# A change to a kernel

A Trainium2 kernel in Tile. Each change is traced through the code before it is run; then its result is given, and at the end why.

## The reference

~~~python
import numpy as np
def setup_inputs():
    B, S, D = 8, 8192, 512
    return {
        "x": np.random.randn(B, S, D).astype(np.float32),
        "lengths": np.random.randint(16, S, size=(B,)).astype(np.int64),
        "w": np.random.randn(D, D).astype(np.float32),
    }
def reference(x, lengths, w):
    B, S, D = x.shape
    pos = np.arange(S)[None, :, None]
    mask = (pos < lengths[:, None, None]).astype(np.float32)
    masked = x * mask
    cs = np.cumsum(masked, axis=1)
    midpoints = (lengths // 2).clip(0)
    b_idx = np.arange(B)
    mid_features = cs[b_idx, midpoints, :]
    return np.matmul(mid_features[:, None, :], w).squeeze(1).astype(np.float32)
import numpy as _np_drawn
_drawn = setup_inputs
def setup_inputs():
    _np_drawn.random.seed(118111574)
    return _drawn()
~~~

## The kernel

This version passes the check below.

~~~python
from contextlib import ExitStack
import concourse.bass as bass
import concourse.tile as tile
from concourse import mybir
from concourse._compat import with_exitstack
F32 = mybir.dt.float32
I32 = mybir.dt.int32
ALU = mybir.AluOpType
AX = mybir.AxisListType
P = 128
@with_exitstack
def kernel_body(
    ctx: ExitStack,
    tc: tile.TileContext,
    x: bass.AP,
    lengths: bass.AP,
    w: bass.AP,
    out: bass.AP,
):
    nc = tc.nc
    ctx.enter_context(nc.allow_non_contiguous_dma(reason="lengths"))
    ctx.enter_context(nc.allow_low_precision(reason="whole numbers below 2**24"))
    B, S, D = x.shape
    U = 4
    KC = D // P
    R = 8
    UB = S // U
    HEAD = 256
    HU = HEAD // U
    PAIRS = B // 2
    C = -(-B * (S // 2 // U + 1 - HU) // P)
    FAR = 1 << 17
    xu = x.rearrange("b (q u) d -> (b q) (u d)", u=U)
    lens_words = lengths.tensor.reshape([B]).bitcast(I32).ap().rearrange("(o t) -> o t", o=1)
    ctx.enter_context(tc.tile_critical(no_gpsimd_drain=True))
    def sb(name, shape, dt=F32):
        return ctx.enter_context(nc.sbuf_tensor(name, shape, dt))
    def ps(name, shape):
        return ctx.enter_context(nc.psum_tensor(name, shape, F32))
    def sem(name):
        return tc.alloc_semaphore(name)
    xf = sb("xf", [P, PAIRS, U * D])
    xt = sb("xt", [P, R, U * D])
    xz = sb("xz", [P, U * D])
    wt = sb("wt", [P, KC, D])
    lens = sb("lens", [1, 2 * B], I32)
    l8 = sb("l8", [1, B], I32)
    l2 = sb("l2", [1, B], I32)
    k_f = sb("k_f", [1, B])
    qe = sb("qe", [1, B])
    up_i = sb("up_i", [1, 1], I32)
    count = sb("count", [1, 1], I32)
    pad = sb("pad", [1, 1])
    row = sb("row", [1, 4 * B])
    ones = sb("ones", [1, P])
    zero = sb("zero", [1, D])
    rank_i = sb("rank_i", [P, 1], I32)
    rank_m = sb("rank_m", [P, 1], I32)
    rank4 = sb("rank4", [P, 1])
    rank = sb("rank", [P, 1])
    q_i = sb("q_i", [P, C], I32)
    v_i = sb("v_i", [P, C * U], I32)
    f_i = sb("f_i", [P, U], I32)
    f_m = sb("f_m", [P, U], I32)
    q = sb("q", [P, C])
    v4 = sb("v4", [P, C * U])
    z = sb("z", [P, C, B + 1])
    ge = sb("ge", [P, C, B])
    idx = sb("idx", [P, C], I32)
    early = sb("early", [P, C, U, B])
    wc = sb("wc", [P, C, U, B])
    wf = sb("wf", [P, PAIRS * (U * B + 2)])
    fold_i = sb("fold_i", [P, B], I32)
    fold_m = sb("fold_m", [P, B], I32)
    fold = sb("fold", [P, B, 4])
    s_sb = sb("s_sb", [P, D])
    mf_sb = sb("mf_sb", [P, KC, 4 * B])
    o_sb = sb("o_sb", [P, P])
    s_ps = ps("s_ps", [P, D])
    mf_ps = [ps(f"mf_ps{k}", [P, D]) for k in range(KC)]
    o_ps = ps("o_ps", [P, D])
    bc_ps = ps("bc_ps", [P, D])
    s_full = [sem(f"full{c}") for c in range(C)]
    s_front = [sem(f"front{k}") for k in range(PAIRS)]
    s_w = [sem(f"w{k}") for k in range(2)]
    s_len, s_out, s_pool, s_dve, s_pe, s_free, s_zero = (
        sem(n) for n in ("len", "out", "pool", "dve", "pe", "free", "zero"))
    END = "gather_end"
    LAST = slice(D - P, D)
    QUARTERS = [slice(k, D - P, KC - 1) for k in range(KC - 1)] + [LAST]
    def sync(sp):
        for f in range(PAIRS):
            sp.dma_start(out=xf[:, f],
                         in_=x[2 * f:2 * f + 2, :HEAD].rearrange("b (q u) d -> b q (u d)", u=U),
                         ).then_inc(s_front[f], 16)
        store(sp, 0)
        sp.wait_ge(s_out, 32)
    def scalar(act):
        act.dma_start(out=lens[:], in_=lens_words).then_inc(s_len, 16)
        act.memzero(xz[:]).then_inc(s_zero, 1)
        store(act, 2)
    def store(eng, j):
        eng.wait_ge(s_dve, marks["out"])
        eng.dma_start(
            out=out.rearrange("b (j n) -> j b n", n=P)[j:j + 2],
            in_=o_sb[32 * j:32 * j + 64:4]).then_inc(s_out, 16)
    def enter(eng, name, count):
        def node(lo, hi, label):
            with nc.body(label, valid_engines=[eng.engine]):
                mid = (lo + hi) // 2
                eng.br_cmp(count, mid, target(mid + 1, hi), target(lo, mid), "IS_GT")
            for a, e in ((mid + 1, hi), (lo, mid)):
                if a < e:
                    node(a, e, target(a, e))
        def target(lo, hi):
            if lo == hi:
                return f"{name}_c{lo - 1}" if lo else f"{name}_tail"
            return f"{name}_n{lo}_{hi}"
        eng.br(target(0, C))
        node(0, C, target(0, C))
    def gpsimd(pool):
        pool.iota(rank_i[:], pattern=[[0, 1]], base=0, channel_multiplier=13)
        pool.iota(q_i[:], pattern=[[P, C]], base=0, channel_multiplier=0).then_inc(s_pool, 1)
        pool.iota(f_i[:], pattern=[[1, U]], base=0, channel_multiplier=U)
        pool.iota(fold_i[:], pattern=[[-1, B]], base=128, channel_multiplier=1)
        pool.iota(v_i[:], pattern=[[P * U, C], [1, U]], base=HEAD, channel_multiplier=0,
                  ).then_inc(s_pool, 1)
        pool.sem_inc(s_free, R)
        def gather(to, c):
            pool.indirect_dma_start(
                out=to, out_offset=None, in_=xu,
                in_offset=bass.IndirectOffsetOnAxis(ap=idx[:, c:c + 1], axis=0),
                bounds_check=B * UB - 1, oob_is_err=False,
            ).then_inc(s_full[c], 16)
        n = pool.alloc_register("n_pool")
        pool.wait_ge(s_dve, marks["count"])
        pool.load(n, count[:])
        pool.wait_ge(s_zero, 1)
        enter(pool, "gp", n)
        for c in range(C - 1, -1, -1):
            with nc.body(f"gp_c{c}", valid_engines=[pool.engine]):
                pool.wait_ge(s_dve, marks["idx"])
                if c:
                    pool.sem_inc(s_free, -1)._wait_ge(s_free, 1)
                    gather(xt[:, c % R], c)
                    pool.br(f"gp_c{c - 1}")
                else:
                    gather(xz[:], c)
                    pool.br("gp_tail")
        with nc.body("gp_tail", valid_engines=[pool.engine]):
            pool.dma_start(out=wt[:, :KC - 1],
                           in_=w[:D - P].rearrange("(p k) d -> p k d", k=KC - 1)).then_inc(s_w[0], 16)
            pool.dma_start(out=wt[:, KC - 1], in_=w[LAST]).then_inc(s_w[1], 16)
            pool.drain()
            pool.br(END)
    marks = {}
    done = [0]
    def vector(dve):
        def step(do, *args, **kw):
            if done[0]:
                dve.wait_ge(s_dve, done[0])
            do(*args, **kw).then_inc(s_dve, 1)
            done[0] += 1
        def mark(name):
            marks[name] = done[0]
        tt = dve.tensor_tensor
        ts = dve.tensor_scalar
        stt = dve.scalar_tensor_tensor
        step(dve.memset, zero[:], 0.0)
        step(dve.memset, ones[:], 1.0)
        mark("ones")
        dve.wait_ge(s_pool, 1)
        step(ts, out=rank_m[:], in0=rank_i[:], scalar1=P - 1, scalar2=None, op0=ALU.bitwise_and)
        step(ts, out=rank[:], in0=rank_m[:], scalar1=0.0, scalar2=None, op0=ALU.add)
        step(ts, out=q[:], in0=q_i[:], scalar1=rank[:], scalar2=None, op0=ALU.add)
        step(ts, out=z[:, :, B], in0=q[:], scalar1=float(FAR), scalar2=None, op0=ALU.add)
        dve.wait_ge(s_len, 16)
        step(ts, out=l8[:], in0=lens[:, ::2], scalar1=3, scalar2=None, op0=ALU.logical_shift_right)
        step(ts, out=k_f[:], in0=l8[:], scalar1=float(1 - HU), scalar2=0.0, op0=ALU.add, op1=ALU.max)
        step(dve.tensor_tensor_scan, out=qe[:], data0=k_f[:], data1=zero[:, :B], initial=0.0,
             op0=ALU.add, op1=ALU.add)
        step(ts, out=up_i[:], in0=qe[:, B - 1:], scalar1=float(P - 1), scalar2=None, op0=ALU.add)
        step(ts, out=count[:], in0=up_i[:], scalar1=7, scalar2=None, op0=ALU.logical_shift_right)
        mark("count")
        step(stt, out=pad[:], in0=count[:], scalar=float(P), in1=qe[:, B - 1:], op0=ALU.mult,
             op1=ALU.subtract)
        step(stt, out=row[:, :B], in0=qe[:], scalar=pad[:], in1=k_f[:], op0=ALU.add,
             op1=ALU.subtract)
        step(ts, out=row[:, B:B + 1], in0=pad[:], scalar1=-1.0, scalar2=float(HU - FAR),
             op0=ALU.mult, op1=ALU.add)
        step(ts, out=row[:, B + 1:2 * B], in0=k_f[:, :B - 1], scalar1=-1.0, scalar2=float(UB),
             op0=ALU.mult, op1=ALU.add)
        step(ts, out=l2[:], in0=lens[:, ::2], scalar1=1, scalar2=None, op0=ALU.logical_shift_right)
        step(stt, out=row[:, 2 * B:3 * B], in0=l2[:], scalar=1.0, in1=lens[:, ::2], op0=ALU.add,
             op1=ALU.min)
        step(stt, out=row[:, 3 * B:], in0=row[:, :B], scalar=float(U), in1=row[:, 2 * B:3 * B],
             op0=ALU.mult, op1=ALU.add)
        mark("row")
        dve.wait_ge(s_pe, 1)
        starts, jumps, rows, ends = (bc_ps[:, k * B:(k + 1) * B] for k in range(4))
        step(tt, out=ge[:], in0=q[:].unsqueeze(2).to_broadcast((P, C, B)),
             in1=starts.unsqueeze(1).to_broadcast((P, C, B)), op=ALU.is_ge)
        step(tt, out=z[:, :, :B], in0=ge[:], in1=jumps.unsqueeze(1).to_broadcast((P, C, B)),
             op=ALU.mult)
        step(dve.tensor_reduce, out=idx[:], in_=z[:], axis=AX.X, op=ALU.add)
        mark("idx")
        step(dve.memset, wf[:], 0.0)
        dve.wait_ge(s_pool, 2)
        step(ts, out=f_m[:], in0=f_i[:], scalar1=HEAD - 1, scalar2=None, op0=ALU.bitwise_and)
        diag = wf[:].rearrange("p (f e) -> p f e", f=PAIRS)
        for h in range(2):
            at = slice(64 * h, 64 * h + 64)
            step(tt, out=diag[at, :, h:h + U * B:B],
                 in0=f_m[at].unsqueeze(1).to_broadcast((64, PAIRS, U)),
                 in1=rows[at, h::2].unsqueeze(2).to_broadcast((64, PAIRS, U)), op=ALU.is_lt)
        mark("front")
        step(ts, out=rank4[:], in0=rank_m[:], scalar1=float(U), scalar2=None, op0=ALU.mult)
        step(ts, out=v4[:], in0=v_i[:], scalar1=rank4[:], scalar2=None, op0=ALU.add)
        step(tt, out=early[:].rearrange("p c u b -> p (c u) b"),
             in0=v4[:].unsqueeze(2).to_broadcast((P, C * U, B)),
             in1=ends.unsqueeze(1).to_broadcast((P, C * U, B)), op=ALU.is_lt)
        step(tt, out=wc[:], in0=early[:], in1=ge[:].unsqueeze(2).to_broadcast((P, C, U, B)),
             op=ALU.mult)
        step(ts, out=fold_m[:], in0=fold_i[:], scalar1=31, scalar2=None, op0=ALU.bitwise_and)
        step(dve.memset, fold[:], 0.0)
        step(ts, out=fold[:, :, 0], in0=fold_m[:], scalar1=0, scalar2=None, op0=ALU.is_equal)
        mark("w")
        dve.wait_ge(s_pe, 2)
        for k in range(KC):
            step(dve.tensor_copy, out=s_sb[:, k * P:(k + 1) * P], in_=s_ps[:, QUARTERS[k]])
        mark("s")
        for k in range(KC):
            dve.wait_ge(s_pe, 3 + k)
            step(dve.tensor_copy, out=mf_sb[:, k], in_=mf_ps[k][:, :4 * B])
        mark("mf")
        dve.wait_ge(s_pe, 3 + KC)
        step(dve.tensor_copy, out=o_sb[:], in_=o_ps[:, :P])
        mark("out")
    def tensor(pe):
        def add(j, weights, rows):
            return pe.matmul(s_ps[32 * j:32 * j + B], lhsT=weights, rhs=rows,
                             start=False, stop=False, skip_group_check=True,
                             tile_position=(0, 32 * j))
        n = pe.alloc_register("n_pe")
        pe.wait_ge(s_dve, marks["ones"])
        for to, width in ((s_ps, D), (o_ps, P)):
            for j in range(4):
                pe.matmul(to[32 * j:32 * j + 32, :width], lhsT=zero[:, :32], rhs=zero[:, :width],
                          start=True, stop=False, skip_group_check=True, tile_position=(0, 32 * j))
        pe.wait_ge(s_dve, marks["row"])
        pe.matmul(bc_ps[:, :4 * B], lhsT=ones[:], rhs=row[:], start=True, stop=True,
                  ).then_inc(s_pe, 1)
        pe.load(n, count[:])
        pe.wait_ge(s_dve, marks["front"])
        for f in range(PAIRS):
            pe.wait_ge(s_front[f], 16)
            for u in range(U):
                at = (f * U + u) * B
                add(u, wf[:, at:at + B], xf[:, f, u * D:(u + 1) * D])
        pe.wait_ge(s_dve, marks["w"])
        enter(pe, "pe", n)
        for c in range(C - 1, -1, -1):
            with nc.body(f"pe_c{c}", valid_engines=[pe.engine]):
                pe.wait_ge(s_full[c], 16)
                rows = xt[:, c % R] if c else xz[:]
                for u in range(U):
                    mm = add(u, wc[:, c, u], rows[:, u * D:(u + 1) * D])
                if c:
                    mm.then_inc(s_free, 1)
                pe.br(f"pe_c{c - 1}" if c else "pe_tail")
        with nc.body("pe_tail", valid_engines=[pe.engine]):
            for j in range(4):
                mm = pe.matmul(s_ps[32 * j:32 * j + 32, :8], lhsT=zero[:, :32], rhs=zero[:, :8],
                               start=False, stop=False, skip_group_check=True,
                               tile_position=(0, 32 * j))
            mm.then_inc(s_pe, 1)
            for k in range(KC):
                pe.wait_ge(s_dve, marks["s"] - KC + k + 1)
                pe.matmul(mf_ps[k][:, :4 * B], lhsT=s_sb[:, k * P:(k + 1) * P],
                          rhs=fold[:].rearrange("p b r -> p (b r)"),
                          start=True, stop=True).then_inc(s_pe, 1)
            for k in range(KC):
                pe.wait_ge(s_dve, marks["mf"] - KC + k + 1)
                if k in (0, KC - 1):
                    pe.wait_ge(s_w[k // (KC - 1)], 16)
                for j in range(4):
                    mm = pe.matmul(o_ps[32 * j:32 * j + 32, :P], lhsT=mf_sb[:, k],
                                   rhs=wt[:, k, j * P:(j + 1) * P], start=False,
                                   stop=(k == KC - 1), skip_group_check=True,
                                   tile_position=(0, 32 * j))
            mm.then_inc(s_pe, 1)
            pe.br(END)
    programs = [(nc.vector, vector, "dv"), (nc.sync, sync, "sy"), (nc.scalar, scalar, "ac"),
                (nc.gpsimd, gpsimd, "gp"), (nc.tensor, tensor, "pe")]
    for eng, _, name in programs:
        eng.br(f"{name}_0")
    for eng, program, name in programs:
        with nc.body(f"{name}_0", valid_engines=[eng.engine]):
            program(eng)
            if name not in ("gp", "pe"):
                eng.br(END)
    nc.switch_bb(END)
_INS = ['x', 'lengths', 'w']
_OUTS = [((8, 512), 'float32')]
def kernel(**inputs):
    import numpy as _np
    import concourse.bacc as _bacc
    import concourse.tile as _tile
    from concourse import mybir as _mybir
    from concourse.bass_utils import run_bass_kernel_spmd as _run
    nc = _bacc.Bacc("TRN2", target_bir_lowering=False, num_devices=1)
    arrays, args = {}, []
    for name in _INS:
        a = _np.ascontiguousarray(inputs[name])
        if a.dtype.kind in "iu":
            a = a.astype(_np.int64)
        arrays[f"in_{name}_dram"] = a
        args.append(nc.dram_tensor(f"in_{name}_dram", a.shape, _mybir.dt.from_np(a.dtype), kind="ExternalInput").ap())
    for i, (shape, dtype) in enumerate(_OUTS):
        dt = _mybir.dt.from_np(_np.dtype(dtype))
        args.append(nc.dram_tensor(f"out_{i}_dram", shape, dt, kind="ExternalOutput").ap())
    with _tile.TileContext(nc) as tc:
        kernel_body(tc, *args)
    r = _run(nc, [arrays], core_ids=[0])
    got = tuple(r.results[0][f"out_{i}_dram"] for i in range(len(_OUTS)))
    return got[0]
~~~

## The check

Each version is built for the chip and then run in the instruction-level simulator with its race detector on. The run must end, and the outputs must be finite and agree with the reference within bounds. A version can fail by a data race, a semaphore race, a deadlock, NaN or inf, wrong values, a read of memory that it has not written, or a refusal by the build. The simulator fills memory that was never written with NaN and refuses most reads of bytes that still belong to an earlier tile. Tile gives a tile its slot at its first write; tiles of one tag take their slots in the order in which the code first writes them, while other ready work may be reordered; a deadlock over slots is found when the kernel is built.

## Change 1, to the kernel above

~~~diff
--- before.py
+++ after.py
@@ -40,6 +40,7 @@
     def sem(name):
         return tc.alloc_semaphore(name)
     xf = sb("xf", [P, PAIRS, U * D])
+    xb = sb("xb", [P, D])
     xt = sb("xt", [P, R, U * D])
     xz = sb("xz", [P, U * D])
     wt = sb("wt", [P, KC, D])
@@ -54,8 +55,9 @@
     row = sb("row", [1, 4 * B])
     ones = sb("ones", [1, P])
     zero = sb("zero", [1, D])
-    rank_i = sb("rank_i", [P, 1], I32)
-    rank_m = sb("rank_m", [P, 1], I32)
+    p_i = sb("p_i", [P, 1], I32)
+    p4 = sb("p4", [P, 1], I32)
+    base = sb("base", [P, 1], I32)
     rank4 = sb("rank4", [P, 1])
     rank = sb("rank", [P, 1])
     q_i = sb("q_i", [P, C], I32)
@@ -70,6 +72,7 @@
     early = sb("early", [P, C, U, B])
     wc = sb("wc", [P, C, U, B])
     wf = sb("wf", [P, PAIRS * (U * B + 2)])
+    wb = sb("wb", [P, B])
     fold_i = sb("fold_i", [P, B], I32)
     fold_m = sb("fold_m", [P, B], I32)
     fold = sb("fold", [P, B, 4])
@@ -82,6 +85,7 @@
     bc_ps = ps("bc_ps", [P, D])
     s_full = [sem(f"full{c}") for c in range(C)]
     s_front = [sem(f"front{k}") for k in range(PAIRS)]
+    s_back = sem("back")
     s_w = [sem(f"w{k}") for k in range(2)]
     s_len, s_out, s_pool, s_dve, s_pe, s_free, s_zero = (
         sem(n) for n in ("len", "out", "pool", "dve", "pe", "free", "zero"))
@@ -89,15 +93,18 @@
     LAST = slice(D - P, D)
     QUARTERS = [slice(k, D - P, KC - 1) for k in range(KC - 1)] + [LAST]
     def sync(sp):
-        for f in range(PAIRS):
-            sp.dma_start(out=xf[:, f],
-                         in_=x[2 * f:2 * f + 2, :HEAD].rearrange("b (q u) d -> b q (u d)", u=U),
-                         ).then_inc(s_front[f], 16)
+        for b in range(B):
+            skip = P if b == B - 1 else 0
+            at = 64 * (b % 2)
+            sp.dma_start(out=xf[at + skip // U:at + HU, b // 2],
+                         in_=x[b, skip:HEAD].rearrange("(q u) d -> q (u d)", u=U),
+                         ).then_inc(s_front[b // 2], 16)
         store(sp, 0)
         sp.wait_ge(s_out, 32)
     def scalar(act):
         act.dma_start(out=lens[:], in_=lens_words).then_inc(s_len, 16)
-        act.memzero(xz[:]).then_inc(s_zero, 1)
+        act.memzero(xz[:])
+        act.memzero(xf[64:64 + P // U, PAIRS - 1]).then_inc(s_zero, 1)
         store(act, 2)
     def store(eng, j):
         eng.wait_ge(s_dve, marks["out"])
@@ -119,7 +126,12 @@
         eng.br(target(0, C))
         node(0, C, target(0, C))
     def gpsimd(pool):
-        pool.iota(rank_i[:], pattern=[[0, 1]], base=0, channel_multiplier=13)
+        for k in range(4):
+            pool.iota(base[32 * k:32 * k + 32], pattern=[[0, 1]],
+                      base=64 * (k % 2) + 8 * (k // 2) + 63 * 8 * k,
+                      channel_multiplier=16).then_inc(s_pool, 1)
+        pool.wait_ge(s_pool, 4)
+        pool.iota(p_i[:], pattern=[[0, 1]], base=0, channel_multiplier=1)
         pool.iota(q_i[:], pattern=[[P, C]], base=0, channel_multiplier=0).then_inc(s_pool, 1)
         pool.iota(f_i[:], pattern=[[1, U]], base=0, channel_multiplier=U)
         pool.iota(fold_i[:], pattern=[[-1, B]], base=128, channel_multiplier=1)
@@ -148,6 +160,7 @@
                     gather(xz[:], c)
                     pool.br("gp_tail")
         with nc.body("gp_tail", valid_engines=[pool.engine]):
+            pool.dma_start(out=xb[:], in_=x[B - 1, :P]).then_inc(s_back, 16)
             pool.dma_start(out=wt[:, :KC - 1],
                            in_=w[:D - P].rearrange("(p k) d -> p k d", k=KC - 1)).then_inc(s_w[0], 16)
             pool.dma_start(out=wt[:, KC - 1], in_=w[LAST]).then_inc(s_w[1], 16)
@@ -169,9 +182,9 @@
         step(dve.memset, zero[:], 0.0)
         step(dve.memset, ones[:], 1.0)
         mark("ones")
-        dve.wait_ge(s_pool, 1)
-        step(ts, out=rank_m[:], in0=rank_i[:], scalar1=P - 1, scalar2=None, op0=ALU.bitwise_and)
-        step(ts, out=rank[:], in0=rank_m[:], scalar1=0.0, scalar2=None, op0=ALU.add)
+        dve.wait_ge(s_pool, 5)
+        step(ts, out=p4[:], in0=p_i[:], scalar1=2, scalar2=None, op0=ALU.logical_shift_right)
+        step(stt, out=rank[:], in0=p4[:], scalar=-63.0, in1=base[:], op0=ALU.mult, op1=ALU.add)
         step(ts, out=q[:], in0=q_i[:], scalar1=rank[:], scalar2=None, op0=ALU.add)
         step(ts, out=z[:, :, B], in0=q[:], scalar1=float(FAR), scalar2=None, op0=ALU.add)
         dve.wait_ge(s_len, 16)
@@ -205,7 +218,8 @@
         step(dve.tensor_reduce, out=idx[:], in_=z[:], axis=AX.X, op=ALU.add)
         mark("idx")
         step(dve.memset, wf[:], 0.0)
-        dve.wait_ge(s_pool, 2)
+        step(dve.memset, wb[:], 0.0)
+        dve.wait_ge(s_pool, 6)
         step(ts, out=f_m[:], in0=f_i[:], scalar1=HEAD - 1, scalar2=None, op0=ALU.bitwise_and)
         diag = wf[:].rearrange("p (f e) -> p f e", f=PAIRS)
         for h in range(2):
@@ -214,7 +228,7 @@
                  in0=f_m[at].unsqueeze(1).to_broadcast((64, PAIRS, U)),
                  in1=rows[at, h::2].unsqueeze(2).to_broadcast((64, PAIRS, U)), op=ALU.is_lt)
         mark("front")
-        step(ts, out=rank4[:], in0=rank_m[:], scalar1=float(U), scalar2=None, op0=ALU.mult)
+        step(ts, out=rank4[:], in0=rank[:], scalar1=float(U), scalar2=None, op0=ALU.mult)
         step(ts, out=v4[:], in0=v_i[:], scalar1=rank4[:], scalar2=None, op0=ALU.add)
         step(tt, out=early[:].rearrange("p c u b -> p (c u) b"),
              in0=v4[:].unsqueeze(2).to_broadcast((P, C * U, B)),
@@ -222,6 +236,7 @@
         step(tt, out=wc[:], in0=early[:], in1=ge[:].unsqueeze(2).to_broadcast((P, C, U, B)),
              op=ALU.mult)
         step(ts, out=fold_m[:], in0=fold_i[:], scalar1=31, scalar2=None, op0=ALU.bitwise_and)
+        step(tt, out=wb[:, B - 1:], in0=p_i[:], in1=rows[:, B - 1:], op=ALU.is_lt)
         step(dve.memset, fold[:], 0.0)
         step(ts, out=fold[:, :, 0], in0=fold_m[:], scalar1=0, scalar2=None, op0=ALU.is_equal)
         mark("w")
@@ -237,8 +252,8 @@
         step(dve.tensor_copy, out=o_sb[:], in_=o_ps[:, :P])
         mark("out")
     def tensor(pe):
-        def add(j, weights, rows):
-            return pe.matmul(s_ps[32 * j:32 * j + B], lhsT=weights, rhs=rows,
+        def add(j, weights, rows, cols=slice(0, D)):
+            return pe.matmul(s_ps[32 * j:32 * j + B, cols], lhsT=weights, rhs=rows,
                              start=False, stop=False, skip_group_check=True,
                              tile_position=(0, 32 * j))
         n = pe.alloc_register("n_pe")
@@ -253,7 +268,9 @@
         pe.load(n, count[:])
         pe.wait_ge(s_dve, marks["front"])
         for f in range(PAIRS):
-            pe.wait_ge(s_front[f], 16)
+            pe.wait_ge(s_front[f], 32)
+            if f == PAIRS - 1:
+                pe.wait_ge(s_zero, 1)
             for u in range(U):
                 at = (f * U + u) * B
                 add(u, wf[:, at:at + B], xf[:, f, u * D:(u + 1) * D])
@@ -269,10 +286,9 @@
                     mm.then_inc(s_free, 1)
                 pe.br(f"pe_c{c - 1}" if c else "pe_tail")
         with nc.body("pe_tail", valid_engines=[pe.engine]):
+            pe.wait_ge(s_back, 16)
             for j in range(4):
-                mm = pe.matmul(s_ps[32 * j:32 * j + 32, :8], lhsT=zero[:, :32], rhs=zero[:, :8],
-                               start=False, stop=False, skip_group_check=True,
-                               tile_position=(0, 32 * j))
+                mm = add(j, wb[:], xb[:, j * P:(j + 1) * P], slice(j * P, (j + 1) * P))
             mm.then_inc(s_pe, 1)
             for k in range(KC):
                 pe.wait_ge(s_dve, marks["s"] - KC + k + 1)
~~~

### Trace

1. Inventory of the diff, in order.
   - New SBUF buffers are `xb` [128,512], `p_i`, `p4`, `base` and `wb` [128,8]. `rank_i` and `rank_m` go.
   - There is a new semaphore `s_back`.
   - `sync` issues eight front loads instead of four, two per `s_front`. Batch 7 skips positions 0..127.
   - `scalar` adds a zero of `xf[64:96, 3]`, and the `s_zero` increment moves onto it.
   - `gpsimd` gets four `base` iotas, each with an increment, then a wait for 4, then `p_i`. Its tail gets a load of `xb`.
   - `vector` waits for 5 and 6 instead of 1 and 2, computes `rank` differently, and clears and fills `wb`.
   - `tensor` waits 32 on each front, plus `s_zero`. In the tail, four `wb`/`xb` matmuls replace four zero matmuls.

2. Space. The growth is 2048 B for `xb`, 32 B for `wb` and a few small words per partition. The big buffers are `xf` 32768, `xt` 65536, `xz` 8192 and `wt` 8192. With C = ceil(8*961/128) = 61, the rest is near 30 KiB. The sum is about 145 KiB, well below 208 KiB. Semaphores number 61+4+1+2+7 = 75. PSUM keeps its seven banks.

3. Is `rank` still a permutation of 0..127? Put p = 32k+i with i = 4a+r.
   - The iota gives `base` = 64(k%2) + 8(k//2) + 504k + 16i, counting channels from the slice's own start.
   - `p4` = 8k+a, and times -63 this is -504k - 63a.
   - The sum is 64(k%2) + 8(k//2) + 64a + 16r - 63a = 64(k%2) + 8(k//2) + a + 16r.
   - For k=0 this gives 0..7, 16..23, 32..39, 48..55. k=2 fills 8..15 and the like, and k=1 and k=3 add 64.
   - At p=0 it is 0; at p=37 (k=1, a=1, r=1) it is 64+1+16 = 81; at p=127 it is 64+8+7+48 = 127.

   Every value occurs once. The largest `base` is 1584+496 = 2080, so the fp32 arithmetic is exact.

4. Does a different permutation break the gather? `q` = 128c+rank feeds both `z` and `ge`, while `rank4` = 4*rank feeds `v4`, so index and weight stay matched. Slots with q < pad lie in c=0. They keep the FAR index, are dropped by `bounds_check`, and land on zeroed `xz`. `rank_m` has no reader left, since `rank4` now reads `rank[:]`.

5. Pool counts. The four `base` iotas take `s_pool` to 4, `pool.wait_ge(s_pool, 4)` is met by them alone, `q_i` makes 5 and `v_i` makes 6.
   - `dve.wait_ge(s_pool, 5)` needs `q_i`, issued after `p_i`. `p_i` has no increment of its own. Can it be late? The Trainium skill's GPSIMD page has each core start the next instruction only after its own share of the last, and has completion need all eight cores, so completed `q_i` implies completed `p_i`.
   - `wait_ge(s_pool, 6)` covers `f_i` in the same way, and `fold_i` with it.

   No other engine increments `s_pool`, so neither threshold can be met by a substitute. The iota destinations start at 0, 32, 64 and 96 and each spans 32 partitions.

6. Front loads by hand.
   - b=0: skip 0, at 0, `xf[0:64, 0]` from `x[0, 0:256]`, 64 rows of 2048 elements.
   - b=3: at 64, `xf[64:128, 1]`.
   - b=6: `xf[0:64, 3]`.
   - b=7: skip 128, `xf[96:128, 3]` from `x[7, 128:256]`, 32 rows.

   Shapes agree. Each `s_front[f]` receives two completions of 16. Two DMAs sharing a semaphore are dangerous at an intermediate count, but the only wait is `pe.wait_ge(s_front[f], 32)`, the full sum, so both have landed.

7. Who writes `xf[64:96, 3]`? `act.memzero(xf[64:64 + P // U, PAIRS - 1])` covers 32 partitions from 64. It shares the free range of the b=6 and b=7 loads, but its partitions 64..95 are disjoint from 0..63 and 96..127, so there is no overlap. PE reads all 128 partitions for f=3 only after `pe.wait_ge(s_zero, 1)`. The weights there may be 1 for batch 7, but they multiply finite zeros, so NaN does not arise.

8. Is `xz` still protected now that its own increment is gone? Pool waits for `s_zero` 1, which sits on the later ScalarE instruction. The PSUM page calls ScalarE's queue strict FIFO and says engine-attached updates fire on completion. The earlier zero is ahead in that queue, so it is taken as finished. Strictly, this rests on in-order completion within one engine. The pages give no counterexample for ScalarE of a later write finishing before an earlier one.

9. Does batch 7 count every position once?
   - Partitions 96..127 have `f_m` = (4p+u)&255, from 128 to 255, matching the skipped load.
   - Positions 0..127 come from `xb[p] = x[7, p]`, with `wb[:, 7] = p_i < rows[7]`. `rows` is min(len//2+1, len), the same bound as the front uses.
   - The other seven columns of `wb` are zero from the memset.

   The gather begins at HEAD=256, as before.

10. `wb` instruction. `in0=p_i[:]` is [128,1] int32 in SBUF, `in1=rows[:, B-1:]` is [128,1] fp32 in PSUM, and the output is one SBUF column. Only one tensor input is in PSUM, as VectorE allows. The step waits for its predecessor through `s_dve`, so the memset is finished. It comes before `mark("w")`, and PE waits for `marks["w"]` before `enter`, hence before the tail. PE does not write `bc_ps` after its single matmul, so there is no bank collision. The new steps shift counts, but marks are read from `done[0]`, and the vector program is traced before the pool and PE ones. The stores are traced earlier, though.

11. That last remark needs testing: `store` reads `marks["out"]`. `programs` lists `nc.vector` first, before sync and scalar, so every mark exists. The remark in step 10 was wrong.

12. Tail matmuls. For j=0..3, `add(j, wb[:], xb[:, 128j:128j+128], slice(128j, 128j+128))` writes `s_ps[32j:32j+8]` on its own quarter of the columns.
    - The start matmuls set the bits of every quadrant over all 512 columns, and nothing clears that bank later, so these accumulate.
    - `fold` adds p = b, 32+b, 64+b and 96+b, so each column quarter enters exactly once.
    - Rows 8..31 hold the initial zeros.

    The removed zero matmuls carried no data. The increment is on the j=3 matmul, and the tensor page has matmuls complete in program order, so VectorE's `s_pe` 2 still covers all writes into `s_ps`.

13. `xb` arrives by a pool DMA at the head of `gp_tail`, with `s_back` rising to 16, and PE waits for 16 before reading. Can this block? Pool reaches its tail after its last gather. It needs `s_free` tokens, which past the first R=8 come from PE chunks whose gathers were already issued. With R=8 and count 61, chunk 60 takes a token first and PE returns one after it. With count 0 both engines go straight to the tail. PE's front part depends on sync, ScalarE and VectorE, and through VectorE's `s_pool` waits on Pool's iotas, which Pool issues before its first wait on `s_dve`, so no cycle forms.

14. Weighing. No count, shape or value disagrees. The riskiest new access is PE's full-height read of `xf[:, 3]`, written by two DMAs and one ScalarE zero. It is closed by `pe.wait_ge(s_front[f], 32)` with `pe.wait_ge(s_zero, 1)`. The remaining doubt is the moved `s_zero` increment of step 8 and the iota's channel origin on a partition slice. The forecast is a pass.

Verdict before the run: it passes the check (chance of passing: 87 in 100).

### Result

The version passed the check. It also gave the right result on a Trainium2 chip.

## Why change 1 passed

A near version failed with a data race:

~~~text
RaceCondition: Serialization hazard (Pool instruction with Q7 core 0 writing SBUF partitions 32-47 then Pool instruction with Q7 core 2 writing SBUF partitions 32-47): the earlier instruction is Pool instruction #7 and engine Pool is only synchronized with Pool instructions through #4 when the current instruction issues; two Q7 cores both reading, or both writing, the same 16 SBUF partitions at the same time can corrupt data and hang the Pool engine (seen on trn2 hardware). Make the Pool engine wait for the earlier instruction's completion before it issues the current one.
Earlier instruction:
[cut]
~~~

From that version to this one:

~~~diff
--- before.py
+++ after.py
@@ -129,5 +129,7 @@
         for k in range(4):
             pool.iota(base[32 * k:32 * k + 32], pattern=[[0, 1]],
-                      base=64 * (k % 2) + 8 * (k // 2) + 63 * 8 * k, channel_multiplier=16)
+                      base=64 * (k % 2) + 8 * (k // 2) + 63 * 8 * k,
+                      channel_multiplier=16).then_inc(s_pool, 1)
+        pool.wait_ge(s_pool, 4)
         pool.iota(p_i[:], pattern=[[0, 1]], base=0, channel_multiplier=1)
         pool.iota(q_i[:], pattern=[[P, C]], base=0, channel_multiplier=0).then_inc(s_pool, 1)
@@ -181,5 +183,5 @@
         step(dve.memset, ones[:], 1.0)
         mark("ones")
-        dve.wait_ge(s_pool, 1)
+        dve.wait_ge(s_pool, 5)
         step(ts, out=p4[:], in0=p_i[:], scalar1=2, scalar2=None, op0=ALU.logical_shift_right)
         step(stt, out=rank[:], in0=p4[:], scalar=-63.0, in1=base[:], op0=ALU.mult, op1=ALU.add)
@@ -218,5 +220,5 @@
         step(dve.memset, wf[:], 0.0)
         step(dve.memset, wb[:], 0.0)
-        dve.wait_ge(s_pool, 2)
+        dve.wait_ge(s_pool, 6)
         step(ts, out=f_m[:], in0=f_i[:], scalar1=HEAD - 1, scalar2=None, op0=ALU.bitwise_and)
         diag = wf[:].rearrange("p (f e) -> p f e", f=PAIRS)
~~~

The easiest place to break is on Pool. The rule comes from the message: two Q7 cores must not both write, or both read, the same 16 SBUF partitions at the same time. Cores are counted from the operand's start partition. So the `base[32 * k:32 * k + 32]` iota for k=1 has core 0 on partitions 32-47 and core 1 on 48-63. The next iota, `p_i[:]`, starts at partition 0 and puts core 2 on 32-47 and core 3 on 48-63. For k=2 and k=3, cores 0 and 1 likewise meet cores 4 to 7. That the destinations are different tensors does not matter.

The near version had no wait between them and failed with "Q7 core 0 writing SBUF partitions 32-47 then Pool instruction with Q7 core 2". The pair is likely the k=1 iota and `p_i`, since the message as printed does not name them. Here each `base` iota carries `.then_inc(s_pool, 1)` and `pool.wait_ge(s_pool, 4)` precedes `p_i`, so all four have completed. Among the four `base` iotas, no two write the same partitions.

The four added increments make `q_i` the fifth and `v_i` the sixth, so `dve.wait_ge(s_pool, 5)` and `dve.wait_ge(s_pool, 6)` keep their old meaning. The later iotas all start at partition 0 and keep the same core on the same partitions.

The trace in hindsight. The forecast was right, but the trace never reached the hazard that the Pool wait prevents. Step 5 checked only that `s_pool` 4 is met by the `base` iotas, and used the core rule for another question, the lateness of `p_i`. Step 14 named the read of `xf[:, 3]` as the riskiest access instead.

Step 10 is false: "The stores are traced earlier, though." `programs` lists `vector` first, as step 11 already corrected. Step 2's sum is slightly off: its four big buffers are 112 KiB, so with near 30 KiB more the sum is about 142 KiB, not 145, which is still well below 208 KiB. These numbers recount correctly: C = 61, 75 semaphores, rank 81 at p=37, largest `base` 2080.

Step 3 guessed that the iota counts channels from its slice's start, and the right values in simulator and on chip settle it. Step 8's doubt about ScalarE completion order drew no race report; the one correct chip run shows no failure there but proves no order.

To carry over. When a change adds Pool instructions on partition slices that do not start at 0, map each one's Q7 cores from its start partition, and check that Pool waits for their completion before an instruction with another start touches the same 16 partitions.
